# A change to a kernel

A Trainium2 kernel in Tile. Each change is traced through the code before it is run; then its result is given, and at the end why.

## The inputs

From the reference program:

~~~python
D_MODEL = 1024
BATCH = 1
SEQ = 512
DEPTH = 1
A_HEADS = 8
A_KV_HEADS = 2
A_HEAD_DIM = 64
WINDOW = 128
BLOCK = 128
B_HEADS = 8
B_NOPE_DIM = 64
B_ROPE_DIM = 32
B_V_DIM = 64
B_Q_RANK = 768
B_KV_RANK = 256
ROPE_THETA = 10000.0
N_GROUPS = 4
EXPERTS_PER_GROUP = 8
N_EXPERTS = N_GROUPS * EXPERTS_PER_GROUP
EXPERT_FF = 256
TOP_K_IN_GROUP = 2
LN_EPS = 1e-5
RMS_EPS = 1e-6
DEEPNORM_ALPHA = (2 * DEPTH) ** 0.25
DEEPNORM_BETA = (8 * DEPTH) ** -0.25
A_Q_COLS = A_HEADS * A_HEAD_DIM
A_KV_COLS = A_KV_HEADS * A_HEAD_DIM
A_WIDTH = A_HEADS * A_HEAD_DIM
B_WIDTH = B_HEADS * B_V_DIM
MIX_WIDTH = A_WIDTH + B_WIDTH
IN_SPLITS = (A_Q_COLS,
             A_Q_COLS + A_KV_COLS,
             A_Q_COLS + 2 * A_KV_COLS,
             A_Q_COLS + 2 * A_KV_COLS + B_Q_RANK,
             A_Q_COLS + 2 * A_KV_COLS + B_Q_RANK + B_KV_RANK)
IN_COLS = A_Q_COLS + 2 * A_KV_COLS + B_Q_RANK + B_KV_RANK + B_ROPE_DIM
NEG_BIG = -1e30
_drawn_inputs = setup_inputs
def setup_inputs(seed: int = 0) -> dict:
    key = jax.random.key(seed)
    ks = jax.random.split(key, 26)
    L, D = DEPTH, D_MODEL
    f32 = jnp.float32
    def nrm(k, shape, scale):
        return jax.random.normal(k, shape, f32) * scale
    offs = jax.random.randint(ks[1], (BATCH, 1), 0, 4096, dtype=jnp.int32)
    positions = jnp.arange(SEQ, dtype=jnp.int32)[None, :] + offs
    return {
        "x": nrm(ks[0], (BATCH, SEQ, D), 1.0),
        "positions": positions,
        "ln_emb_g": 1.0 + nrm(ks[2], (D,), 0.02),
        "ln_emb_b": nrm(ks[3], (D,), 0.02),
        "w_in": nrm(ks[4], (L, D, IN_COLS), D ** -0.5),
        "a_sink": nrm(ks[5], (L, A_HEADS), 1.0),
        "q_a_norm_g": 1.0 + nrm(ks[6], (L, B_Q_RANK), 0.02),
        "w_q_b": nrm(ks[7], (L, B_Q_RANK, B_HEADS * (B_NOPE_DIM + B_ROPE_DIM)), B_Q_RANK ** -0.5),
        "kv_a_norm_g": 1.0 + nrm(ks[8], (L, B_KV_RANK), 0.02),
        "w_kv_b": nrm(ks[9], (L, B_KV_RANK, B_HEADS * (B_NOPE_DIM + B_V_DIM)), B_KV_RANK ** -0.5),
        "out_norm_a_g": 1.0 + nrm(ks[10], (L, A_WIDTH), 0.02),
        "out_norm_b_g": 1.0 + nrm(ks[11], (L, B_WIDTH), 0.02),
        "w_out": nrm(ks[12], (L, MIX_WIDTH, D), MIX_WIDTH ** -0.5 * DEEPNORM_BETA),
        "ln_attn_g": 1.0 + nrm(ks[13], (L, D), 0.02),
        "ln_attn_b": nrm(ks[14], (L, D), 0.02),
        "w_group": nrm(ks[15], (L, D, N_GROUPS), D ** -0.5),
        "b_group": nrm(ks[16], (L, N_GROUPS), 0.01),
        "w_expert": nrm(ks[17], (L, D, N_EXPERTS), D ** -0.5),
        "b_expert": nrm(ks[18], (L, N_EXPERTS), 0.01),
        "w_gate": nrm(ks[19], (L, N_EXPERTS, D, EXPERT_FF), D ** -0.5),
        "w_up": nrm(ks[20], (L, N_EXPERTS, D, EXPERT_FF), D ** -0.5),
        "w_down": nrm(ks[21], (L, N_EXPERTS, EXPERT_FF, D), EXPERT_FF ** -0.5 * DEEPNORM_BETA),
        "ln_ffn_g": 1.0 + nrm(ks[22], (L, D), 0.02),
        "ln_ffn_b": nrm(ks[23], (L, D), 0.02),
    }
def setup_inputs(seed=0):
    import zlib
    import numpy as np
    out = dict(_drawn_inputs(seed))
    spreads = {}
    factors = {'a_sink': 8.0,
     'q_a_norm_g': 5.322,
     'kv_a_norm_g': 4.053,
     'out_norm_a_g': 42.89,
     'out_norm_b_g': 45.474,
     'b_group': 27.894,
     'b_expert': 8.0,
     'ln_ffn_g': 22.529,
     'ln_ffn_b': 23.212}
    for name, (base, spread) in spreads.items():
        noise = np.random.default_rng([zlib.crc32(name.encode()), seed]).standard_normal(out[name].shape)
        drawn = base * np.exp(spread * noise) if base else spread * noise
        out[name] = __import__('jax').numpy.asarray(drawn.astype(out[name].dtype))
    for name, factor in factors.items():
        out[name] = (out[name] * factor).astype(out[name].dtype)
    return out
~~~

## The kernel

This version passes the check below. Parts that the changes do not touch are left out, as marked.

~~~python
from collections import deque
from contextlib import ExitStack
import numpy as np
import concourse.bass as bass
import concourse.bacc as bacc
import concourse.tile as tile
from concourse.bass import ds
from concourse import mybir
from concourse.bass_utils import run_bass_kernel_spmd
F32 = mybir.dt.float32
F32R = mybir.dt.float32r
BF16 = mybir.dt.bfloat16
I32 = mybir.dt.int32
U32 = mybir.dt.uint32
AF = mybir.ActivationFunctionType
ALU = mybir.AluOpType
AX = mybir.AxisListType
P = 128
S = 512
D = 1024
NT = S // P
NK = D // P
H = 8
NE = 32
FF = 256
CAP = 64
NCOMB = 2
LN_EPS = 1e-5
RMS_EPS = 1e-6
ALPHA = 2.0 ** 0.25
BIG = 1e30
C_ID = 0
C_IOTA = C_ID + 128
C_TOK = C_IOTA + CAP
C_DESC = C_TOK + NT
C_CAPS = C_DESC + NE
C_KEEP = C_CAPS + 7
C_MASK = C_KEEP
C_TRI = C_MASK + 384
C_INVA = C_TRI + 128
C_INVB = C_INVA + 32
C_N = C_INVB + 16
# ... lines 43 to 58 left out
def f32v(ap):
    return ap.bitcast(F32)
def build(tc, A, out, dbg=None):
    nc = tc.nc
    V, SC, PO, PE, SY = nc.vector, nc.scalar, nc.gpsimd, nc.tensor, nc.sync
    top = ExitStack()
    def pool(stack, name, bufs=1, side="left", space=None):
        if space is None:
            return stack.enter_context(tc.tile_pool(name=name, bufs=bufs, side=side, reuse_waits="tile"))
        return stack.enter_context(tc.tile_pool(name=name, bufs=bufs, space=space, reuse_waits="tile"))
    def dump(name, ap):
        if dbg is not None and name in dbg:
            SY.dma_start(out=dbg[name], in_=ap)
    yd = nc.dram_tensor("moe_rows", (2 * S, D), F32, kind="Internal").ap()
    side = deque()
    def tick(width=1):
        for g in list(side)[:width]:
            try:
                next(g)
            except StopIteration:
                side.remove(g)
    with top:
# ... lines 81 to 83 left out
        z = [hp.tile([P, D], F32, name=f"z{t}") for t in range(NT)]
        Mb = [hp.tile([P, NE], BF16, name=f"Mb{t}") for t in range(NT)]
        cnti = hp.tile([P, NE // 2 + 1], I32, name="cnti")
        cmb = [hp.tile([P, NE, 3], F32R, name=f"cmb{t}") for t in range(NT)]
        posm = [hp.tile([P, NE], F32, name=f"posm{t}") for t in range(NT)]
        m1 = pool(top, "m1")
        qall = m1.tile([P, NT, H, P], F32R, name="qall", tag="gu2")
        kall = m1.tile([P, 2, 2, S], F32R, name="kall", tag="dn2")
        vas = ExitStack()
        vap = pool(vas, "va")
        va0 = vap.tile([P, NT, P], F32, name="va0")
# ... lines 95 to 101 left out
        cst = cp.tile([P, C_KEEP], F32, name="cst")
        xs = []
        def load_x(t):
            x_ = lp.tile([P, D], F32, name="xt", bufs=3)
            for i in range(2):
                SY.dma_start(out=x_[:, 512 * i:512 * i + 512], in_=A["x"][0, t * P:(t + 1) * P, 512 * i:512 * i + 512])
            xs.append(x_)
        def bvec(pl, src, n, name):
            t = pl.tile([P, n], F32, name=name)
            SY.dma_start(out=t, in_=src.partition_broadcast(P))
            return t
# ... lines 113 to 116 left out
        def chunk_load(pieces):
            n = sum(w for _, w in pieces)
            hs = []
            for kk in range(2):
                wf = wp.tile([P, 4, 512], F32, name="wf", bufs=2)
# ... lines 122 to 127 left out
                wh = wp.tile([P, 4, 512], F32R, name="wh", bufs=2)
                wl = wp.tile([P, 4, 512], F32R, name="wl", bufs=2)
# ... lines 130 to 132 left out
        ident = cst[:, C_ID:C_ID + P]
# ... lines 134 to 137 left out
        mhalf = cp.tile([P, 4], F32, name="mhalf")
        V.memset(mhalf, -0.5)
        def rsqrt(dst, src, mul, eps, post=None):
            n = dst.shape[-1]
            t = small.tile([P, n], F32, name="rsq_t")
            V.tensor_scalar(t, src, mul, eps, ALU.mult, ALU.add)
            if post is None:
                PO.tensor_tensor(dst, t, mhalf[:, :n], ALU.pow)
            else:
                t2 = small.tile([P, n], F32, name="rsq_t2")
                PO.tensor_tensor(t2, t, mhalf[:, :n], ALU.pow)
                V.tensor_scalar(dst, t2, post, None, ALU.mult)
        def ln_stats(src):
            st = small.tile([P, 2, 6], F32, name="ln_st")
            for i in range(2):
                V.bn_stats(st[:, i, :], src[:, 512 * i:512 * i + 512])
            mv = small.tile([P, 2], F32, name="ln_mv")
            V.bn_aggr(mv, st.rearrange("p a b -> p (a b)"))
            rs = small.tile([P, 1], F32, name="ln_rs")
            rsqrt(rs, mv[:, 1:2], 1.0, LN_EPS)
            return mv, rs
        def layer_norm(src, dst, g, b, tmp, parts=1):
            mv, rs = ln_stats(src)
            w = D // parts
            for i in range(parts):
                sl = slice(w * i, w * i + w)
                V.scalar_tensor_tensor(tmp[:, sl], src[:, sl], mv[:, 0:1], g[:, sl], ALU.subtract, ALU.mult)
                V.scalar_tensor_tensor(dst[:, sl], tmp[:, sl], rs, b[:, sl], ALU.mult, ALU.add)
        def split(src, hi, lo, ev=None):
            SC.copy(hi, src)
            (ev or V).tensor_tensor(lo, src, f32v(hi), ALU.subtract)
        def mm3(ps, ah, al, bh, bl, first, last):
            PE.matmul(ps, ah, bh, start=first, stop=False)
            PE.matmul(ps, ah, bl, start=False, stop=False)
            PE.matmul(ps, al, bh, start=False, stop=last)
        ps = pool(top, "ps", bufs=1, space=bass.MemoryType.PSUM)
        def pmm():
            return ps.tile([P, 512], F32, name="pmm", bufs=2)
        def pwo():
            return ps.tile([P, 512], F32, name="pwo", bufs=2)
        def ptr(dt=F32):
            return ps.tile([P, 512], dt, name="ptr", bufs=2)
        def pac():
            return ps.tile([P, 512], F32, name="pac", bufs=1)
        over = []
        def psd(kind):
            tag = {"sum": "pwo", "turn": "ptr" if over else "psd", "logit": "pac" if over else "psd"}.get(kind, "psd")
            return ps.tile([P, 512], F32, name="psd", tag=tag, bufs=2 if tag in ("ptr", "pwo") else 1)
        flip = [0]
        def pproj():
            flip[0] += 1
            return pwo() if flip[0] % 2 else pmm()
        hth = hpl.tile([P, NK, S], F32R, name="hth")
        htl = hpl.tile([P, NK, S], F32R, name="htl")
        chunks = []
        for t in range(NT):
# ... lines 194 to 197 left out
            tmp = lp.tile([P, D], F32, name="lnt")
# ... lines 199 to 212 left out
        cst2 = tp.tile([P, C_N - C_INVA], F32, name="cst2")
        SY.dma_start(out=cst2, in_=A["cst"][:, C_INVA:])
        posi = tp.tile([P, NT], I32, name="posi")
        SY.dma_start(out=posi, in_=A["positions"][0].rearrange("(t p) -> p t", p=P))
        posf = tp.tile([P, NT], F32, name="posf")
        V.tensor_copy(posf, posi)
        NF = 48
        ang = tp.tile([P, NT, NF], F32, name="ang")
# ... lines 221 to 223 left out
        kf = tp.tile([P, NT, NF], F32, name="kf")
        MAGIC = 12582912.0
# ... lines 226 to 234 left out
        hpi = tp.tile([P, 1], F32, name="hpi")
        V.memset(hpi, float(np.pi / 2))
        sn = tp.tile([P, NT, NF], F32, name="sn")
        cs = tp.tile([P, NT, NF], F32, name="cs")
        SC.activation(sn, ang, AF.Sin)
        V.scalar_tensor_tensor(ang, ang, -1.0, ang, ALU.mult, ALU.max)
        SC.activation(cs, ang, AF.Sin, bias=hpi, scale=-1.0)
        def rope_tab(o, n, mul, nm):
            ct = cqp.tile([P, NT, 2, n], F32, name=f"ct{nm}")
            st = cqp.tile([P, NT, 2, n], F32, name=f"st{nm}")
            for j in range(2):
                V.tensor_scalar(ct[:, :, j, :], cs[:, :, o:o + n], mul, None, ALU.mult)
                V.tensor_scalar(st[:, :, j, :], sn[:, :, o:o + n], mul if j else -mul, None, ALU.mult)
            return ct, st
# ... lines 249 to 251 left out
        def rope(dst, src, tab, t, nh, n, scr, scale=None):
            ct, st = tab
            w = 2 * n
            t1 = scr.tile([P, nh, w], F32, name="rp1")
            t2 = scr.tile([P, nh, w], F32, name="rp2")
# ... lines 257 to 272 left out
        rbias = cp.tile([P, 36], F32, name="rbias")
        SY.dma_start(out=rbias[:, 0:4], in_=A["b_group"][0].partition_broadcast(P))
        SY.dma_start(out=rbias[:, 4:36], in_=A["b_expert"][0].partition_broadcast(P))
        gq = cp.tile([P, 6], F32, name="gq")
        gkv = cp.tile([P, 2], F32, name="gkv")
        goa = cp.tile([P, 4], F32, name="goa")
        gob = cp.tile([P, 4], F32, name="gob")
# ... lines 280 to 283 left out
        identr = cqp.tile([P, P], F32R, name="identr")
        V.tensor_copy(identr, ident)
        zr = tp.tile([P, D], F32, name="zr")
# ... lines 287 to 290 left out
        cth = cqp.tile([P, 8, S], F32R, name="cth")
        ctl = cqp.tile([P, 8, S], F32R, name="ctl")
        ssq = [cqp.tile([P, 4], F32, name=f"ssq{t}") for t in range(NT)]
        rq = [cqp.tile([P, 2], F32, name=f"rq{t}") for t in range(NT)]
        krr = [cqp.tile([P, 32], F32, name=f"krr{t}") for t in range(NT)]
# ... lines 296 to 298 left out
        def chunk(ch):
            n, hs = ch
            for t in range(NT):
                pp = pproj()
                for k in range(NK):
                    wh, wl = hs[k // 4]
                    mm3(pp[:, :n], hth[:, k, t * P:(t + 1) * P], htl[:, k, t * P:(t + 1) * P],
                        wh[:, k % 4, :n], wl[:, k % 4, :n], k == 0, k == NK - 1)
                yield t, pp
        def low_rank(t, pp, kk):
            cq_ = scr.tile([P, 512], F32, name="cqt")
            SC.copy(cq_, pp)
            pt = ptr()
            for k in range(4):
                PE.transpose(pt[:, k * P:(k + 1) * P], cq_[:, k * P:(k + 1) * P], ident)
            o = (slice(None), slice(4 * kk, 4 * kk + 4), slice(t * P, (t + 1) * P))
            split(pt.rearrange("p (a b) -> p a b", a=4), cth[o], ctl[o])
        for t, pp in chunk(chunks[0]):
            jk = scr.tile([P, 512], BF16, name="junk")
            SC.activation(jk, pp, AF.Square, accum_out=ssq[t][:, 0:1])
            low_rank(t, pp, 0)
        for t, pp in chunk(chunk_load([(1280, 512)])):
            for j in range(2):
                jk = scr.tile([P, 512], BF16, name="junk")
# ... lines 323 to 328 left out
        for t, pp in chunk(chunk_load([(1792, 32), (512, 256)])):
            rope(krr[t].unsqueeze(1), pp[:, 0:32].unsqueeze(1), tabb, t, 1, 16, scr)
            kr_ = scr.tile([P, 2, 64], F32, name="kar")
            rope(kr_, pp[:, 32:160].rearrange("p (a b) -> p a b", a=2), tabk, t, 2, 32, scr)
            SC.copy(va0[:, t], pp[:, 160:288])
            k2 = scr.tile([P, 2, 2, 2, 64], F32R, name="ka2")
# ... lines 335 to 338 left out
            for i in range(4):
                PE.transpose(pt[:, i * P:(i + 1) * P],
                             k2[:, i // 2, i % 2].rearrange("p a b -> p (a b)"), identr)
            SC.copy(kah[:, :, t * P:(t + 1) * P],
                    f32v(pt[:, 0:256]).rearrange("p (a b) -> p a b", a=2))
            V.tensor_copy(kal[:, :, t * P:(t + 1) * P],
                          f32v(pt[:, 256:512]).rearrange("p (a b) -> p a b", a=2))
        for t, pp in chunk(chunk_load([(0, 512)])):
            qr_ = scr.tile([P, H, 64], F32, name="qar")
            rope(qr_, pp.rearrange("p (a b) -> p a b", a=H), tabq, t, H, 32, scr)
            q2 = scr.tile([P, H, 2, 64], F32R, name="qa2")
            split(qr_, q2[:, :, 0, :], q2[:, :, 1, :])
            for hh in range(2):
                pt = ptr(F32R)
                for i in range(4):
                    PE.transpose(pt[:, i * P:(i + 1) * P],
                                 q2[:, 4 * hh + i].rearrange("p a b -> p (a b)"), identr)
                (SC.copy if hh else V.tensor_copy)(
                    qa[t][:, 4 * hh:4 * hh + 4, :], f32v(pt).rearrange("p (a b) -> p a b", a=4))
        p1.close()
        bst = ExitStack()
        bp = pool(bst, "bkv")
        kth = bp.tile([96, H, S], F32R, name="kth")
        ktl = bp.tile([96, H, S], F32R, name="ktl")
        qth = bp.tile([96, H, S], F32R, name="qth")
        qtl = bp.tile([96, H, S], F32R, name="qtl")
        vb = [bp.tile([P, H, 64], F32, name=f"vb{t}") for t in range(NT)]
# ... lines 366 to 368 left out
        def wprep(dram, g, nk, c0, n):
            hi = w2.tile([P, 6, 384], F32R, name="w2h", bufs=1)
            lo = w2.tile([P, 6, 384], F32R, name="w2l", bufs=1)
            hi, lo = [x_.rearrange("p a b -> p (a b)")[:, :nk * n]
                      .rearrange("p (a b) -> p a b", a=nk) for x_ in (hi, lo)]
            for k in range(nk):
                wf = w2.tile([P, 512], F32, name="wf2", bufs=3)
                SY.dma_start(out=wf[:, :n], in_=dram[k * P:(k + 1) * P, c0:c0 + n])
                SC.activation(hi[:, k, :], wf[:, :n], AF.Copy, scale=g[:, k:k + 1])
                V.scalar_tensor_tensor(lo[:, k, :], wf[:, :n], g[:, k:k + 1], f32v(hi[:, k, :]),
                                       ALU.mult, ALU.subtract)
            return hi, lo
        def heads(src, hi, lo, c, t):
            pt = ptr()
            for i in range(4):
                PE.transpose(pt[:96, i * P:(i + 1) * P], src[:, i, :], ident)
            o = (slice(None), slice(4 * c, 4 * c + 4), slice(t * P, (t + 1) * P))
            split(pt[:96].rearrange("p (a b) -> p a b", a=4), hi[o], lo[o])
        for c in range(2):
            wh, wl = wprep(A["w_kv_b"][0], gkv, 2, 512 * c, 512)
            for t in range(NT):
                ts_ = slice(t * P, (t + 1) * P)
                kt_ = scr.tile([P, 4, 96], F32, name="ktok")
# ... lines 392 to 401 left out
        for c in range(2):
            wh, wl = wprep(A["w_q_b"][0], gq, 6, 384 * c, 384)
            for t in range(NT):
                ts_ = slice(t * P, (t + 1) * P)
                qt_ = scr.tile([P, 4, 96], F32, name="qtok")
# ... lines 407 to 417 left out
        woh = m2.tile([P, 4, D], F32R, name="wobh", tag="h2h")
        wol = m2.tile([P, 4, D], F32R, name="wobl", tag="gu0")
# ... lines 420 to 423 left out
        va = scr.tile([P, NT, P], F32, name="va", bufs=1)
        PO.tensor_copy(va, va0)
        mask = scr.tile([P, 384], F32, name="mask", bufs=1)
        SY.dma_start(out=mask, in_=A["cst"][:, C_MASK:C_MASK + 384])
        def wout(hi, lo, r0, g, stage):
            for k in range(4):
                wf = stage(k)
                SY.dma_start(out=wf, in_=A["w_out"][0, r0 + k * P:r0 + (k + 1) * P, :])
                SC.activation(hi[:, k, :], wf, AF.Copy, scale=g[:, k:k + 1])
                V.scalar_tensor_tensor(lo[:, k, :], wf, g[:, k:k + 1], f32v(hi[:, k, :]), ALU.mult, ALU.subtract)
            return hi, lo
        def finish(t, po, wo):
            woh, wol = wo
            oh = fin.tile([P, 4, P], F32R, name="aoh", bufs=2)
            ol = fin.tile([P, 4, P], F32R, name="aol", bufs=2)
            split(po.rearrange("p (a b) -> p a b", a=4), oh, ol)
            sq = fin.tile([P, 4, P], F32, name="asq")
            SC.activation(sq.rearrange("p a b -> p (a b)"), po, AF.Square)
            s1 = fin.tile([P, P], F32, name="asum")
            V.tensor_reduce(s1, sq.rearrange("p a b -> p b a"), AX.X, ALU.add)
            yield
            for c in range(2):
                pp = pwo()
                for k in range(4):
                    mm3(pp, oh[:, k, :], ol[:, k, :], woh[:, k, 512 * c:512 * c + 512],
                        wol[:, k, 512 * c:512 * c + 512], k == 0, k == 3)
                    if k == 1:
                        if c == 0:
                            sp = psd("sum")
                            PE.matmul(sp[:, 0:1], s1, iota1[:, 0:1], start=True, stop=True)
                            rr = small.tile([P, 1], F32, name="rr")
                            rsqrt(rr, sp[:, 0:1], 1.0 / 512, RMS_EPS)
# ... lines 456 to 459 left out
        def normed(pr, den, n, eng):
            rc = small.tile([P, 1], F32, name="rc")
            V.reciprocal(rc, den)
            eng.tensor_scalar(pr[:, :n], pr[:, :n], rc, None, ALU.mult)
            return pr
        def scores_b(t, h):
            sp = pmm()
            ts_ = slice(t * P, (t + 1) * P)
            mm3(sp, qth[:, h, ts_], qtl[:, h, ts_], kth[:, h, :], ktl[:, h, :], True, True)
            nm = small.tile([P, 1], F32, name="bnm")
            V.tensor_reduce(nm, sp, AX.X, ALU.max, negate=True)
            pr = scr.tile([P, S + 1], F32, name="pr", bufs=3)
            den = small.tile([P, 1], F32, name="den")
            SC.activation(pr[:, :S], sp, AF.Exp, bias=nm, accum_out=den)
            return normed(pr, den, S, V if h % 2 else PO)
        def scores_a(t, h):
            k0, k1 = max(0, t - 1), min(NT, t + 2)
            nk = (k1 - k0) * P
            mo = P if t == 0 else 0
            g = h // 4
            sp = pmm()
            PE.matmul(sp[:, :nk], qa[t][:, h, :], kah[:, g, k0 * P:k1 * P], start=True, stop=False)
            PE.matmul(sp[:, :nk], qa[t][:, h, :], kal[:, g, k0 * P:k1 * P], start=False, stop=True)
            sm = scr.tile([P, 385], F32, name="sm", bufs=2)
            nm = small.tile([P, 1], F32, name="anm")
            V.tensor_tensor_reduce(sm[:, :nk], sp[:, :nk], mask[:, mo:mo + nk], 1.0,
                                   nsink[:, h:h + 1], ALU.add, ALU.min, nm)
            PO.tensor_copy(sm[:, nk:nk + 1], nsink[:, h:h + 1])
            pr = scr.tile([P, S + 1], F32, name="pr", bufs=3)
            den = small.tile([P, 1], F32, name="den")
            SC.activation(pr[:, :nk + 1], sm[:, :nk + 1], AF.Exp, bias=nm, scale=-1.0, accum_out=den)
            return normed(pr, den, nk, V)
        def probs_t(pr, n, ev):
            pt = ptr()
            for k in range(n):
                PE.transpose(pt[:, k * P:(k + 1) * P], pr[:, k * P:(k + 1) * P], ident)
            pT = scr.tile([P, S], F32, name="pT", bufs=3)
            ev(pT[:, :n * P], pt[:, :n * P])
            return pT
        def attend(units, done, hook=lambda i: None, width=lambda i: 1, boost=lambda i: ExitStack(), evs=(SC.copy, V.tensor_copy)):
            prs, pts = {}, {}
            n = len(units)
            for i in range(n + 3):
                with boost(i):
# ... lines 504 to 508 left out
                    if i >= 4 and i % 2 == 0:
                        (t, h0, _, vfn, k0, nk), h1 = units[i - 4], units[i - 3][1]
                        if h0 == 0:
                            po = pac()
                        pp = pts.pop(i - 4), pts.pop(i - 3)
                        for k in range(nk):
# ... lines 515 to 521 left out
        wob = wout(woh, wol, 512, gob, lambda k: bp.tile([P, D], F32, name="wfo", bufs=2))
        attend([(t, h, scores_b, lambda k, h: vb[k][:, h, :], 0, NT) for t in range(NT) for h in range(H)],
               lambda t, po: side.append(finish(t, po, wob)))
        bst.close()
        vas.close()
        m4 = pool(top, "m4")
        m6 = pool(top, "m6")
        pieces = {0: (m2, m3), 1: (m4, m4), 2: (m1, m1), 3: (m6, m6)}
        def src(w, e):
            w = w[0, ds(e, 1)] if not isinstance(e, int) else w[0, e:e + 1]
            return w.rearrange("o (p k) f -> p (o k) f", p=P)
        def load_gu(e, slot):
            gu = pieces[slot][0].tile([P, 2, 8, FF], F32, name=f"w_gu{slot}", tag=f"gu{slot}")
            for k, nm in enumerate(("w_gate", "w_up")):
                SY.dma_start(out=gu[:, k], in_=src(A[nm], e))
            return gu
        def load_dn(e, slot):
            dn = pieces[slot][1].tile([P, 2, D], F32, name=f"w_dn{slot}", tag=f"dn{slot}")
            SY.dma_start(out=dn, in_=src(A["w_down"], e))
            return dn
        def load_pair(e0, slots):
            gu1 = load_gu(e0 + 1, slots[1])
            dn0, dn1 = [load_dn(e0 + i, slots[i]) for i in range(2)]
            gu0 = load_gu(e0, slots[0])
            return (gu0, dn0), (gu1, dn1)
        als = ExitStack()
        rp_ = pool(ats, "route", side="right")
        wop = pool(als, "woa")
        woah = wop.tile([P, 4, D], F32R, name="woah")
        woal = wop.tile([P, 4, D], F32R, name="woal")
        wf3 = m6.tile([P, 4, D], F32, name="wf3", tag="gu3")
        woa = wout(woah, woal, 0, goa, lambda k: wf3[:, k])
        lngb = m6.tile([P, 2, D], F32, name="lngb", tag="dn3")
        for i, nm in enumerate(("ln_attn_g", "ln_attn_b")):
            SY.dma_start(out=lngb[:, i], in_=A[nm][0].partition_broadcast(P))
        lg2, lb2 = lngb[:, 0], lngb[:, 1]
        wr = rp_.tile([P, NK, 36], F32, name="wr")
        SY.dma_start(out=wr[:, :, 0:4], in_=A["w_group"][0].rearrange("(k p) g -> p k g", p=P))
        SY.dma_start(out=wr[:, :, 4:36], in_=A["w_expert"][0].rearrange("(k p) g -> p k g", p=P))
        trif = rp_.tile([P, P], F32, name="trif")
        SY.dma_start(out=trif, in_=A["cst"][:, C_TRI:C_TRI + P])
        tri = rp_.tile([P, P], BF16, name="tri")
        V.tensor_copy(tri, trif)
        onesb = rp_.tile([P, P], BF16, name="onesb")
        V.memset(onesb, 1.0)
        def rt_(n, nm):
            return rp_.tile([P, n], F32, name=nm, bufs=2)
        def first(vals, n, mx, nm, other=None):
            c_ = rt_(n, f"fc{n}")
            V.scalar_tensor_tensor(c_, vals, mx, desc[:, NE - n:], ALU.is_equal, ALU.mult)
            m_ = rt_(1, f"fm{n}")
            V.tensor_reduce(m_, c_, AX.X, ALU.max)
            o_ = rt_(n, nm)
            if other is None:
                V.tensor_scalar(o_, c_, m_, None, ALU.is_equal)
            else:
                V.tensor_scalar(o_, c_, m_, other, ALU.is_lt, ALU.mult)
            return o_
        h2 = {}
        sel0, wk = [], []
        wait = 3
        def count(t):
            pc = psd("count")
            for u in range(t):
                PE.matmul(pc[:, 0:NE], onesb, Mb[u], start=(u == 0), stop=False)
            PE.matmul(pc[:, 0:NE], tri, Mb[t], start=(t == 0), stop=True)
            V.scalar_tensor_tensor(posm[t], pc[:, 0:NE], 1.0, Mb[t], ALU.add, ALU.mult)
        def finish_a(t, po):
            yield from finish(t, po, woa)
            if t == NT - 1:
                als.close()
                wk.append(pool(top, "work2", bufs=2))
            if t == 0:
                h2["h"] = m2.tile([P, NT, D], F32R, name="h2hi", tag="h2h")
            last = t == NT - 1
            dump(f"za{t}", z[t])
            mv, rs = ln_stats(z[t])
            if last:
                zt, hT = [[wk[0].tile([P, 512], F32, name=nm, tag="xT", bufs=8) for _ in range(2)] for nm in ("zt", "h2T")]
            else:
                zt = rp_.tile([P, 2, 512], F32, name="zt", bufs=1)
                hT = rp_.tile([P, 2, 512], F32, name="h2T", bufs=1)
                zt, hT = [[x_[:, i] for i in range(2)] for x_ in (zt, hT)]
            if t == 0:
                nb = small.tile([P, 1], F32, name="ln_nb")
                V.scalar_tensor_tensor(nb, mv[:, 0:1], -1.0, rs, ALU.mult, ALU.mult)
            for i in range(2):
                sl = slice(512 * i, 512 * i + 512)
                if t == 0:
                    SC.activation(zt[i], z[t][:, sl], AF.Identity, scale=rs, bias=nb)
                    V.tensor_tensor(zt[i], zt[i], lg2[:, sl], ALU.mult)
                    PO.tensor_tensor(zt[i], zt[i], lb2[:, sl], ALU.add)
                else:
                    V.scalar_tensor_tensor(zt[i], z[t][:, sl], mv[:, 0:1], lg2[:, sl], ALU.subtract, ALU.mult)
                    V.scalar_tensor_tensor(zt[i], zt[i], rs, lb2[:, sl], ALU.mult, ALU.add)
            h2l[t] = hp.tile([P, D], F32R, name=f"h2l{t}", tag=f"z{t}")
            for _ in range(wait):
                yield
            for i in range(2):
                pt = psd("turn")
                for k in range(4):
                    PE.transpose(pt[:, k * P:(k + 1) * P], zt[i][:, k * P:(k + 1) * P], ident)
                (V.tensor_copy if last and i else SC.copy)(hT[i], pt)
            for i in range(2):
                sl = slice(512 * i, 512 * i + 512)
                hh = h2["h"][:, t, sl]
                SC.copy(hh, zt[i])
                PO.tensor_tensor(h2l[t][:, sl], zt[i], f32v(hh), ALU.subtract)
            yield
            pl = psd("logit")
            for k in range(NK):
                PE.matmul(pl[:, 0:36], hT[k // 4][:, k % 4 * P:k % 4 * P + P], wr[:, k, :], start=(k == 0), stop=(k == NK - 1))
            lgt = rp_.tile([P, 36], F32, name="lgt", bufs=2)
            V.tensor_tensor(lgt, pl[:, 0:36], rbias, ALU.add)
            yield
            gl, el = lgt[:, 0:4], lgt[:, 4:36]
            gm = rt_(1, "gm")
            V.tensor_reduce(gm, gl, AX.X, ALU.max)
            G = first(gl, 4, gm, "G", -BIG)
# ... lines 641 to 645 left out
            mi = rp_.tile([P, 8], U32, name="mi", bufs=2)
# ... lines 647 to 664 left out
            SC.activation(e2, e2, AF.Exp)
            dn = rt_(1, "dn")
            V.scalar_tensor_tensor(dn, e2, 1.0, gs_, ALU.add, ALU.mult)
            w2 = rt_(2, "w2")
            V.reciprocal(w2[:, 0:1], dn)
            V.tensor_tensor(w2[:, 1:2], w2[:, 0:1], e2, ALU.mult)
            V.tensor_scalar(M2, iota1[:, :NE], mf[:, 1:2], None, ALU.is_equal)
            V.scalar_tensor_tensor(cmb[t][:, :, 0], M2, 512.0, toks[:, t:t + 1].to_broadcast([P, NE]),
                                   ALU.mult, ALU.add)
            wc = rt_(NE, "wc")
            V.tensor_scalar(wc, M1, w2[:, 0:1], None, ALU.mult)
            V.scalar_tensor_tensor(wc, M2, w2[:, 1:2], wc, ALU.mult, ALU.add)
            V.tensor_copy(cmb[t][:, :, 1], wc)
            V.tensor_tensor(cmb[t][:, :, 2], wc, f32v(cmb[t])[:, :, 1], ALU.subtract)
            if last:
                pn = psd("count")
# ... lines 681 to 684 left out
                ge_ = rp_.tile([P, NE // 2, 7], F32, name="pge", bufs=1)
# ... lines 686 to 691 left out
        def select(pos):
            sel = []
            for t in range(NT):
                n = pos[t].shape[-1]
                sl = wk[0].tile([P, 4, CAP], F32R, name="sel", bufs=8)
                V.tensor_tensor(sl[:, :n], pos[t].unsqueeze(2).to_broadcast([P, n, CAP]),
                                iota1.unsqueeze(1).to_broadcast([P, n, CAP]), ALU.is_equal)
                sel.append(sl.rearrange("p a b -> p (a b)")[:, :n * CAP])
            return sel
        def select_two(p):
            return select([posm[t][:, 2 * p:2 * p + 4] for t in range(NT)])
        def gather_first(sel, xT):
            pgs = [ps.tile([P, 2, 4 * CAP], F32, name="pg0", tag=tg, bufs=2) for tg in ("pmm", "pmm", "pwo", "pwo")]
            for ts in (range(NT - 1), (NT - 1,)):
                for j2, pg in enumerate(pgs):
                    for jj in range(2):
                        j = 2 * j2 + jj
                        for t in ts:
                            PE.matmul(pg[:, jj], h2["h"][:, t, j::8], sel[t], start=(t == 0 and jj == 0), stop=False)
                            PE.matmul(pg[:, jj], h2l[t][:, j::8], sel[t], start=False, stop=(t == NT - 1 and jj == 1))
            for j2, pg in enumerate(pgs):
                x_ = wk[0].tile([P, 2, 4 * CAP], F32, name="xT", bufs=8)
                (SC.copy if j2 % 2 else V.tensor_copy)(x_, pg)
                xT.append(x_)
        h2l = {}
        units = []
        for t in range(NT):
            k0, k1 = max(0, t - 1), min(NT, t + 2)
            units += [(t, h, scores_a, lambda k, h: va[:, k, 64 * (h // 4):64 * (h // 4) + 64], k0, k1 - k0)
                      for h in range(H)]
        def hook(i):
            if i == 12:
                h2["w0"] = load_pair(0, (0, 1))
                h2["gu3"] = load_gu(3, 3)
        attend(units, lambda t, po: side.append(finish_a(t, po)), hook, lambda i: 2,
               lambda i: tc.high_priority(200), (SC.copy, SC.copy))
        over.append(1)
        while side:
            tick(4)
# ... lines 731 to 734 left out
        m7 = pool(top, "m7", side="right")
        pieces.update({4: (m7, m7), 5: (m5, m5)})
        RING = 6
        def gather(sel, xT):
            n = sel[0].shape[-1]
            for j2 in range(4):
                x_ = wk[0].tile([P, 2, 4 * CAP], F32, name="xT", bufs=8)
                pg = ps.tile([P, 2, 4 * CAP], F32, name="p_g", tag="pmm", bufs=2)
                for jj in range(2):
                    j = 2 * j2 + jj
                    for t in range(NT):
                        PE.matmul(pg[:, jj, :n], h2["h"][:, t, j::8], sel[t], start=(t == 0), stop=False)
                        PE.matmul(pg[:, jj, :n], h2l[t][:, j::8], sel[t], start=False, stop=(t == NT - 1))
                (SC.copy if j2 % 2 else V.tensor_copy)(x_[:, :, :n], pg[:, :, :n])
                xT.append(x_)
                yield
        def places(sel, cm):
            pi = ps.tile([P, 512], F32, name="p_i", tag="psd", bufs=1)
            for t in range(NT):
                PE.matmul(pi[:, 0:6], sel[t], cm[t].rearrange("p a b -> p (a b)"), start=(t == 0), stop=(t == NT - 1))
            pis = wk[0].tile([P, 6], F32, name="pis", bufs=2)
            V.tensor_copy(pis, pi[:, 0:6])
            row = wk[0].tile([P, 1], F32, name="row", bufs=3)
            wsl = wk[0].tile([P, 1], F32, name="wsl", bufs=3)
            for i in range(2):
                hs = slice(64 * i, 64 * i + 64)
                V.tensor_copy(row[hs], pis[hs, 3 * i:3 * i + 1])
                V.tensor_tensor(wsl[hs], pis[hs, 3 * i + 1:3 * i + 2], pis[hs, 3 * i + 2:3 * i + 3], ALU.add)
            return row, wsl
        def rows(row):
            idx = wk[0].tile([P, 1], I32, name="idx", bufs=6)
            tt = wk[0].tile([P, 1], F32, name="idt", bufs=3)
            V.tensor_scalar(tt, row, 0.0, 4096.0, ALU.is_equal, ALU.mult)
            V.scalar_tensor_tensor(idx, row, -1.0, tt, ALU.add, ALU.add)
            return idx
        def hidden(xT, ws, q=0, meanwhile=lambda i: None):
            pg = ps.tile([P, 2, FF], F32, name="p_gu", tag="ptr", bufs=2)
            for j in range(8):
                for i in range(2):
                    PE.matmul(pg[64 * i:64 * i + 64], xT[j // 2][:, j % 2, 64 * (2 * q + i):64 * (2 * q + i) + 64],
                              ws[i][0][:, :, j, :], start=(j == 0), stop=(j == 7))
            hid = wk[0].tile([P, FF], F32, name="hid", bufs=1)
            SC.activation(hid, pg[:, 0, :], AF.Silu)
            V.tensor_tensor(hid, hid, pg[:, 1, :], ALU.mult)
            meanwhile(0)
            pt = ps.tile([P, 4, P], F32, name="p_t", tag="pac", bufs=1)
            for j in range(2):
                PE.transpose(pt[:, j, :], hid[:, j::2], ident)
            hT = wk[0].tile([P, 2, P], F32, name="hidT", bufs=1)
            V.tensor_copy(hT, pt[:, :2])
            meanwhile(1)
            return hT
        def down(hT, ws, put):
            for n in range(2):
                py = ps.tile([P, 512], F32, name="p_y", tag="pwo", bufs=2)
                for j in range(2):
                    for i in range(2):
                        PE.matmul(py[64 * i:64 * i + 64, :], hT[:, j, 64 * i:64 * i + 64],
                                  ws[i][1][:, j, 512 * n:512 * n + 512], start=(j == 0), stop=(j == 1))
                put(slice(512 * n, 512 * n + 512), py)
        def scatter(hT, ws, place, slot):
            y = pieces[slot][0].tile([P, D], F32, name="y", tag=f"gu{slot}")
            row, wsl = place
            idx = rows(row)
            def put(sl, py):
                if sl.start:
                    SC.mul(y[:, sl], py, wsl)
                else:
                    V.tensor_scalar(y[:, sl], py, wsl, None, ALU.mult)
            down(hT, ws, put)
            PO.indirect_dma_start(out=yd, out_offset=bass.IndirectOffsetOnAxis(ap=idx[:, :1], axis=0),
                                  in_=y, in_offset=None, bounds_check=2 * S - 1, oob_is_err=False)
        def slots(p):
            return (2 * p) % RING, (2 * p + 1) % RING
        NP = NE // 2
        ND = NP - NCOMB
        gu2, dn2 = load_gu(2, 2), load_dn(2, 2)
        gu5, dn5 = load_gu(5, 5), load_dn(5, 5)
        dn3 = load_dn(3, 3)
        dn4, gu4 = load_dn(4, 4), load_gu(4, 4)
        ws = {0: h2["w0"], 1: ((gu2, dn2), (h2["gu3"], dn3)), 2: ((gu4, dn4), (gu5, dn5))}
        with tc.manual_schedule(engines={PE.engine}):
            sel, xT = sel0, xT0
            for p in range(ND):
                q = p % 2
                if q == 0:
                    if p:
                        sel, xT = nsel, nxT
                    nsel, nxT = select_two(p + 2), []
                    g = gather(nsel, nxT)
                pl = places([s_[:, P * q:P * q + P] for s_ in sel], [cmb[t][:, 2 * p:2 * p + 2] for t in range(NT)])
                hT = hidden(xT, ws[p], q, lambda i: next(g))
                scatter(hT, ws[p], pl, slots(p)[0])
                if p + 3 < NP:
                    ws[p + 3] = load_pair(2 * p + 6, slots(p + 3))
        free = slots(ND - 1)
        nmax = nc.values_load(cnti[0:1, NP:NP + 1], min_val=0, max_val=S // CAP)
        with tc.If(nmax > 0):
            with tc.For_i(0, NP) as p_:
                more = nc.values_load(cnti[0:1, ds(p_, 1)], min_val=0, max_val=S // CAP)
                off = wk[0].tile([P, 1], F32, name="off", bufs=1)
                V.memset(off, 0.0)
                with tc.For_i(0, more) as r_:
                    V.tensor_scalar(off, off, float(CAP), None, ALU.add)
                    pos2, cmb2 = [], []
                    for t in range(NT):
                        a_ = wk[0].tile([P, 2], F32, name=f"pos2{t}", bufs=1)
                        V.tensor_copy(a_, posm[t][:, ds(p_ * 2, 2)])
                        V.tensor_scalar(a_, a_, off, None, ALU.subtract)
                        b_ = wk[0].tile([P, 2, 3], F32R, name=f"cmb2{t}", bufs=1)
                        V.tensor_copy(b_, f32v(cmb[t])[:, ds(p_ * 2, 2)])
                        pos2.append(a_)
                        cmb2.append(b_)
                    sel2 = select(pos2)
                    xT2 = []
                    for _ in gather(sel2, xT2):
                        pass
                    w_ = load_pair(p_ * 2, free)
                    scatter(hidden(xT2, w_), w_, places(sel2, cmb2), free[0])
        def ring(slot, part, shape, dt, nm):
            pl = pieces[slot][0 if part == "gu" else 1]
            return pl.tile(shape, dt, name=nm, tag=f"{part}{slot}")
        top.enter_context(tc.manual_schedule(engines={V.engine, SC.engine, SY.engine, PE.engine, PO.engine}))
        s0, s1 = free
        rows0 = ring(s0, "gu", [P, NT, D], F32, "rows0")
        rows1 = ring(s1, "gu", [P, NT, D], F32, "rows1")
        gb = ring(s0, "dn", [P, 2, D], F32, "gb3")
        for t in range(NT):
            for k, r in enumerate((rows0, rows1)):
                SY.dma_start(out=r[:, t], in_=yd[S * k + t * P:S * k + (t + 1) * P, :])
            if t == 0:
                for i, nm in enumerate(("ln_ffn_g", "ln_ffn_b")):
                    SY.dma_start(out=gb[:, i], in_=A[nm][0].partition_broadcast(P))
        ids = wk[0].tile([P, 4, P], F32R, name="ids", tag="xT", bufs=8)
        idr, iah, ial = [ids[:, i] for i in range(3)]
        V.tensor_copy(idr, ident)
        V.tensor_scalar(iah, ident, ALPHA, None, ALU.mult)
        V.scalar_tensor_tensor(ial, ident, ALPHA, f32v(iah), ALU.mult, ALU.subtract)
        def last_places(p, sel):
            se = [s_[:, P * (p % 2):P * (p % 2) + P] for s_ in sel]
            wsl = places(se, [cmb[t][:, 2 * p:2 * p + 2] for t in range(NT)])[1]
            pt = ps.tile([P, S], F32R, name="p_t", tag="pac", bufs=1)
            for t in range(NT):
                PE.transpose(pt[:, t * P:(t + 1) * P], se[t], idr)
            sT = wk[0].tile([P, S], F32R, name="sT", tag="xT", bufs=8)
            SC.copy(sT, f32v(pt))
            return sT, wsl
        def weighted(p, place, hT, y2):
            wsl = place[1]
            def put(sl, py):
                n = sl.start // 512
                SC.activation(y2[0][n], py, AF.Copy, scale=wsl)
                V.scalar_tensor_tensor(y2[1][n], py, wsl, f32v(y2[0][n]), ALU.mult, ALU.subtract)
            down(hT, ws[p], put)
            return place[0], y2
        def halves(t):
            return [[t[:, k, 512 * n:512 * n + 512] for n in range(2)] for k in range(2)]
        parts = []
        pzs = {}
        tags = {(0, 0): "pmm", (0, 1): "pmm", (1, 0): "psd", (1, 1): "ptr", (2, 0): "ptr", (2, 1): "pac",
                (3, 0): "pwo", (3, 1): "pwo"}
        def pz_res(t, n):
            tg = tags[t, n]
            pzs[t, n] = ps.tile([P, 512], F32, name="pz", tag=tg, bufs=1 if tg in ("psd", "pac") else 2)
            sl = slice(512 * n, 512 * n + 512)
            for k, (a_, b_) in enumerate(((iah, h2["h"][:, t]), (iah, h2l[t]), (ial, h2["h"][:, t]))):
                PE.matmul(pzs[t, n], a_, b_[:, sl], start=(k == 0), stop=False)
        def pz_part(t, n, i, last=False):
            sT, y2 = parts[i]
            for k in range(2):
                PE.matmul(pzs[t, n], sT[:, t * P:(t + 1) * P], y2[k][n], start=False, stop=last and k == 1)
        early = ((0, 0), (0, 1), (1, 0))
        sel, xT = nsel, nxT
        pls = [last_places(ND, sel), last_places(ND + 1, sel)]
        hT = hidden(xT, ws[ND], 0, lambda i: pz_res(*early[i]))
        y2 = ring(slots(ND)[0], "gu", [P, 2, D], F32R, "y2")
        parts.append(weighted(ND, pls[0], hT, halves(y2)))
        def meanwhile(i):
            if i:
                return
            pz_res(*early[2])
            for tn in early:
                pz_part(*tn, 0)
        hT = hidden(xT, ws[ND + 1], 1, meanwhile)
        y2 = ring(slots(ND + 1)[0], "gu", [P, 2, D], F32R, "y2")
        pz_res(1, 1)
        pz_part(1, 1, 0)
        parts.append(weighted(ND + 1, pls[1], hT, halves(y2)))
        for t in range(NT):
            for n in range(2):
# ... lines 925 to 934 left out
        st = [[small.tile([P, n], F32, name=f"st{t}{i}", bufs=1) for i, n in enumerate((2, 1, 1, 1, 1))] for t in range(NT)]
        for i in range(NT + 2):
            if i < NT:
                sm, nm, sq, rs, nb = st[i]
                for n in range(2):
                    rw = rows0[:, i, 512 * n:512 * n + 512]
                    V.tensor_tensor_reduce(rw, pzs[i, n], rw, 1.0, 0.0, ALU.add, ALU.add, sm[:, n:n + 1])
                V.tensor_scalar(nm, sm[:, 0:1], sm[:, 1:2], -1.0 / D, ALU.add, ALU.mult)
                jk = wk[0].tile([P, D], BF16, name="jk", tag="xT", bufs=8)
                SC.activation(jk, rows0[:, i], AF.Square, bias=nm, accum_out=sq)
            if 1 <= i <= NT:
                t = i - 1
                sm, nm, sq, rs, nb = st[t]
                rsqrt(rs, sq, 1.0 / D, LN_EPS)
                PO.tensor_tensor(nb, nm, rs, ALU.mult)
                for n in range(2):
                    sl = slice(512 * n, 512 * n + 512)
                    SC.activation(rows1[:, t, sl], rows0[:, t, sl], AF.Identity, scale=rs, bias=nb)
            if 2 <= i:
                t = i - 2
                for n in range(2):
                    sl = slice(512 * n, 512 * n + 512)
                    V.tensor_tensor(rows1[:, t, sl], rows1[:, t, sl], gb[:, 0, sl], ALU.mult)
                    (V if t == NT - 1 or n else PO).tensor_tensor(rows1[:, t, sl], rows1[:, t, sl], gb[:, 1, sl], ALU.add)
                    SY.dma_start(out=out[0, t * P:(t + 1) * P, sl], in_=rows1[:, t, sl])
_INS = ["x", "positions", "ln_emb_g", "ln_emb_b", "w_in", "a_sink", "q_a_norm_g", "w_q_b", "kv_a_norm_g", "w_kv_b",
        "out_norm_a_g", "out_norm_b_g", "w_out", "ln_attn_g", "ln_attn_b", "w_group", "b_group", "w_expert",
        "b_expert", "w_gate", "w_up", "w_down", "ln_ffn_g", "ln_ffn_b"]
def kernel(**inputs):
    nc = bacc.Bacc("TRN2", target_bir_lowering=False, num_devices=1)
    arrays, aps = {}, {}
    for name in _INS:
        a = np.ascontiguousarray(inputs[name])
        arrays[f"in_{name}"] = a
        aps[name] = nc.dram_tensor(f"in_{name}", a.shape, mybir.dt.from_np(a.dtype), kind="ExternalInput").ap()
    c = shape_constants()
    arrays["cst"] = c
    aps["cst"] = nc.dram_tensor("cst", c.shape, F32, kind="ExternalInput").ap()
    out = nc.dram_tensor("out", (1, S, D), F32, kind="ExternalOutput").ap()
# ... lines 974 to 978 left out
~~~

## The check

Each version is built for the chip and then run in the instruction-level simulator with its race detector on. The run must end, and the outputs must be finite and agree with the reference within bounds. A version can fail by a data race, a semaphore race, a deadlock, NaN or inf, wrong values, a read of memory that it has not written, or a refusal by the build. The simulator fills memory that was never written with NaN and refuses most reads of bytes that still belong to an earlier tile. Tile gives a tile its slot at its first write; tiles of one tag take their slots in the order in which the code first writes them, while other ready work may be reordered; a deadlock over slots is found when the kernel is built.

## Change 1, to the kernel above

~~~diff
--- before.py
+++ after.py
@@ -540,9 +540,8 @@
             SY.dma_start(out=dn, in_=src(A["w_down"], e))
             return dn
         def load_pair(e0, slots):
-            gu1 = load_gu(e0 + 1, slots[1])
+            gu0, gu1 = [load_gu(e0 + i, slots[i]) for i in range(2)]
             dn0, dn1 = [load_dn(e0 + i, slots[i]) for i in range(2)]
-            gu0 = load_gu(e0, slots[0])
             return (gu0, dn0), (gu1, dn1)
         als = ExitStack()
         rp_ = pool(ats, "route", side="right")
@@ -597,7 +596,7 @@
             dump(f"za{t}", z[t])
             mv, rs = ln_stats(z[t])
             if last:
-                zt, hT = [[wk[0].tile([P, 512], F32, name=nm, tag="xT", bufs=8) for _ in range(2)] for nm in ("zt", "h2T")]
+                zt, hT = [[wk[0].tile([P, 512], F32, name=nm, tag="xT", bufs=6) for _ in range(2)] for nm in ("zt", "h2T")]
             else:
                 zt = rp_.tile([P, 2, 512], F32, name="zt", bufs=1)
                 hT = rp_.tile([P, 2, 512], F32, name="h2T", bufs=1)
@@ -710,7 +709,7 @@
                             PE.matmul(pg[:, jj], h2["h"][:, t, j::8], sel[t], start=(t == 0 and jj == 0), stop=False)
                             PE.matmul(pg[:, jj], h2l[t][:, j::8], sel[t], start=False, stop=(t == NT - 1 and jj == 1))
             for j2, pg in enumerate(pgs):
-                x_ = wk[0].tile([P, 2, 4 * CAP], F32, name="xT", bufs=8)
+                x_ = wk[0].tile([P, 2, 4 * CAP], F32, name="xT", bufs=6)
                 (SC.copy if j2 % 2 else V.tensor_copy)(x_, pg)
                 xT.append(x_)
         h2l = {}
@@ -738,7 +737,7 @@
         def gather(sel, xT):
             n = sel[0].shape[-1]
             for j2 in range(4):
-                x_ = wk[0].tile([P, 2, 4 * CAP], F32, name="xT", bufs=8)
+                x_ = wk[0].tile([P, 2, 4 * CAP], F32, name="xT", bufs=6)
                 pg = ps.tile([P, 2, 4 * CAP], F32, name="p_g", tag="pmm", bufs=2)
                 for jj in range(2):
                     j = 2 * j2 + jj
@@ -792,8 +791,8 @@
                         PE.matmul(py[64 * i:64 * i + 64, :], hT[:, j, 64 * i:64 * i + 64],
                                   ws[i][1][:, j, 512 * n:512 * n + 512], start=(j == 0), stop=(j == 1))
                 put(slice(512 * n, 512 * n + 512), py)
-        def scatter(hT, ws, place, slot):
-            y = pieces[slot][0].tile([P, D], F32, name="y", tag=f"gu{slot}")
+        def scatter(hT, ws, place):
+            y = wk[0].tile([P, D], F32, name="y", bufs=1)
             row, wsl = place
             idx = rows(row)
             def put(sl, py):
@@ -822,9 +821,13 @@
                         sel, xT = nsel, nxT
                     nsel, nxT = select_two(p + 2), []
                     g = gather(nsel, nxT)
-                pl = places([s_[:, P * q:P * q + P] for s_ in sel], [cmb[t][:, 2 * p:2 * p + 2] for t in range(NT)])
-                hT = hidden(xT, ws[p], q, lambda i: next(g))
-                scatter(hT, ws[p], pl, slots(p)[0])
+                pl = []
+                def meanwhile(i):
+                    next(g)
+                    if i == 0:
+                        pl.append(places([s_[:, P * q:P * q + P] for s_ in sel], [cmb[t][:, 2 * p:2 * p + 2] for t in range(NT)]))
+                hT = hidden(xT, ws[p], q, meanwhile)
+                scatter(hT, ws[p], pl[0])
                 if p + 3 < NP:
                     ws[p + 3] = load_pair(2 * p + 6, slots(p + 3))
         free = slots(ND - 1)
@@ -850,7 +853,7 @@
                     for _ in gather(sel2, xT2):
                         pass
                     w_ = load_pair(p_ * 2, free)
-                    scatter(hidden(xT2, w_), w_, places(sel2, cmb2), free[0])
+                    scatter(hidden(xT2, w_), w_, places(sel2, cmb2))
         def ring(slot, part, shape, dt, nm):
             pl = pieces[slot][0 if part == "gu" else 1]
             return pl.tile(shape, dt, name=nm, tag=f"{part}{slot}")
@@ -865,7 +868,7 @@
             if t == 0:
                 for i, nm in enumerate(("ln_ffn_g", "ln_ffn_b")):
                     SY.dma_start(out=gb[:, i], in_=A[nm][0].partition_broadcast(P))
-        ids = wk[0].tile([P, 4, P], F32R, name="ids", tag="xT", bufs=8)
+        ids = wk[0].tile([P, 4, P], F32R, name="ids", tag="xT", bufs=6)
         idr, iah, ial = [ids[:, i] for i in range(3)]
         V.tensor_copy(idr, ident)
         V.tensor_scalar(iah, ident, ALPHA, None, ALU.mult)
@@ -876,7 +879,7 @@
             pt = ps.tile([P, S], F32R, name="p_t", tag="pac", bufs=1)
             for t in range(NT):
                 PE.transpose(pt[:, t * P:(t + 1) * P], se[t], idr)
-            sT = wk[0].tile([P, S], F32R, name="sT", tag="xT", bufs=8)
+            sT = wk[0].tile([P, S], F32R, name="sT", tag="xT", bufs=6)
             SC.copy(sT, f32v(pt))
             return sT, wsl
         def weighted(p, place, hT, y2):
@@ -940,7 +943,7 @@
                     rw = rows0[:, i, 512 * n:512 * n + 512]
                     V.tensor_tensor_reduce(rw, pzs[i, n], rw, 1.0, 0.0, ALU.add, ALU.add, sm[:, n:n + 1])
                 V.tensor_scalar(nm, sm[:, 0:1], sm[:, 1:2], -1.0 / D, ALU.add, ALU.mult)
-                jk = wk[0].tile([P, D], BF16, name="jk", tag="xT", bufs=8)
+                jk = wk[0].tile([P, D], BF16, name="jk", tag="xT", bufs=6)
                 SC.activation(jk, rows0[:, i], AF.Square, bias=nm, accum_out=sq)
             if 1 <= i <= NT:
                 t = i - 1
~~~

### Trace

1. The diff, hunk by hunk.
- `load_pair`: DMA order becomes gu0, gu1, dn0, dn1 instead of gu1, dn0, dn1, gu0. Tags `gu{slot}` and `dn{slot}` are unchanged.
- `finish_a`, last tile: four `zt`/`h2T` tiles of tag `xT`, bufs 8 to 6.
- `gather_first`: four `xT` tiles, bufs 6.
- `gather`: four `xT` tiles per call, bufs 6.
- `scatter`: `y` leaves tag `gu{slot}` for a new `wk[0]` tag `y`, bufs=1; the `slot` argument goes.
- Main loop: `places` moves into a `meanwhile` callback, run at i == 0 after `next(g)`; PSUM tag `psd`, tiles `pis`, `row`, `wsl`.
- Overflow loop: the `scatter` call loses its slot.
- `ids`, `sT` and `jk` of tag `xT`: bufs 6.

2. `load_pair`. In the hook, `load_pair(0, (0, 1))` now issues gu0 first. Tag `gu0` in m2 holds `wol` (`wobl`) until the B-side `finish` matmuls have read it. Could the load block something those matmuls need? They read `woh`/`wol`, `oh`/`ol` and `s1`, made by engines from tiles loaded before, and the constant `iota1`, loaded before too. The printed `finish` lines issue no DMA. In the main loop, `load_pair(2 * p + 6, slots(p + 3))` takes slots(p+3) = slots(p), since 2(p+3) mod 6 = 2p mod 6; for p=0 these are 0 and 1. gu0 and gu1 wait for the `hidden` matmuls of pair p, dn0 and dn1 for its `down` matmuls. All precede the call in code. The return tuple keeps its pairing. This place closes on the read positions.

3. Space in work2. `xT` tiles are 512 × 4 = 2048 bytes per partition; two fewer give back 4096. `y` is 1024 × 4 = 4096 with bufs=1. The net change is 0 bytes.

4. `y` with one buffer. Trip p=0: V writes columns 0:512, SC writes 512:1024, and the Pool indirect DMA reads `y`. Trip p=1 needs the slot again, so its first write waits for that DMA's completion. The DMA waits for `idx` and `y`, and for the earlier writes of `yd`; `idx` comes from `row`, which `places` made before `down`. Nothing of p=1 is needed, so the wait ends. In the overflow loop the same tile is written and drained per trip. Both halves are written before the DMA, so no unwritten bytes are read. Operand kinds are unchanged: PSUM `py` in, SBUF fp32 out, `wsl` as a [P,1] scalar.

5. `places` inside `hidden`. For p=0, q=0: PE does 16 matmuls into `p_gu`, then `meanwhile(0)` does `next(g)` (gather j2=0), then four `places` matmuls into `p_i`, then the `hid` transposes. `p_i` has tag `psd`, bufs 1; the previous reader is `V.tensor_copy(pis, pi[:, 0:6])`, earlier in code. V needs `hid` from SC and `p_gu`, both already issued. Does `pl[0]` exist when `scatter` takes it? `hidden` calls `meanwhile(0)` unconditionally, so the list has one element. The closure reads `p`, `q`, `sel` and `g` while the trip still holds them. Tag `sel` carries 4 current and 4 next tiles, with bufs=8; the next `select_two` comes two trips later, after the last `places` of the old ones. The callback closes.

6. `xT` at the start. Writes 1 to 4 are `zt`, `zt`, `h2T`, `h2T`; writes 5 to 8 come from `gather_first`. Writes 7 and 8 reuse slots of these `zt` and `h2T` tiles; the readers of `zt` are the turn transposes and the `SC.copy`/`PO.tensor_tensor` that make `h2["h"]` and `h2l[3]`, and those of `h2T` are the logit matmuls, whose results lead to `sel0`. The gather matmuls with t=3 already need those results before the copies. Its call site is left out, but this data dependence stands. Six slots are enough here.

7. `xT` in the main loop. At p=0, `xT0` holds 4 and the gather adds 2, giving 6. At p=1, the `hidden` matmuls that read the old four come before `meanwhile(0)` in the manual PE order; the third new tile then takes the first released slot. A middle pair of trips, p=6 and 7, is the same: 4+2, then 2 reused of 4. At p=12 and 13 (ND = 16 − 2 = 14), `select_two(14)` and its gather fill four tiles `nxT` for pairs 14 and 15. They are live when the loop ends.

8. `xT` in the overflow block. Who reads `nxT`, and when? After the block: `sel, xT = nsel, nxT`, then `hidden(xT, ws[ND], 0, ...)` and `hidden(xT, ws[ND + 1], 1, meanwhile)`. So four slots remain held throughout `with tc.If(nmax > 0)`. Inside, `for _ in gather(sel2, xT2): pass` writes four more tiles before `hidden(xT2, w_)` reads any. `hidden` is the first reader of xT2, and its j=0..7 matmuls need `xT[j // 2]` for all of 0..3. Demand is 4 + 4 = 8.
- With 8 slots: exactly enough, which explains the old constant.
- With 6 slots: j2=0 and j2=1 take the last two. The copy of j2=2 needs a third slot.
- Releasable candidates are `nxT`, whose last readers come after the If, and xT2[0]/xT2[1], whose reader `hidden(xT2, w_)` comes later and itself needs xT2[2] and xT2[3].

Could the scheduler pull the `nxT` readers ahead? An If block is scheduled as a discrete unit, and those readers follow it in code, in an order that is fixed on PE; the PE transposes before them and their callback need `ids`, of the same tag `xT` and first written after the block's tiles. Could the block be skipped because `nmax` is 0? The body is still traced and scheduled when the kernel is built, so slot allocation must succeed. Each of these waits depends on a later instruction behind the blocked write: a cycle over slots.

9. `xT` in the tail, checked independently. Before `hidden(xT, ws[ND], ...)` come `ids`, then `last_places(ND, sel)` and `last_places(ND + 1, sel)`, each with one `sT`. Live: 4 + 1 + 2 = 7 against 6. The second `SC.copy(sT, f32v(pt))` would wait for the `hidden` of pair 15 (last reader of `xT`), or for `ids` or the first `sT`, used by `pz_res` and `pz_part` later. SC, PE and V are under `manual_schedule` there, so SC must finish that copy before `SC.activation(hid, pg[:, 0, :], AF.Silu)` of pair 14. The PE transposes of that `hid` precede pair 15's matmuls. This is a second cycle, not avoidable by reordering.

10. `jk` of tag `xT` comes after the pz work, when `xT`, `ids` and `sT` are being released; it adds no fault.

11. Weighing. `y`, the moved `places` and the load order hold. Cutting tag `xT` to six slots holds in the steady loop but not in the overflow body (8 live) nor in the tail (7 live). The overflow body is met first, and both are certain on every schedule. No data is ever misread, because the allocation cannot proceed. The forecast is a deadlock over slots, found when the kernel is built.

Verdict before the run: it deadlocks (chance of passing: 2 in 100).

### Result

The version deadlocked.

~~~text
DeadlockException: Deadlock detected!
Tile xT_5549 (needed by I-5479, BassTileConditionalBlock from kernel.py::835) is waiting for a slot of tag 'xT' (without tag= or offset=, a tile's tag is its name) of pool 'work2' (bufs=6); only 4 of that tag's slots are held (by xT_5282, xT_5319, xT_5388, xT_5425), but this control-flow block can't start until as many are free as its body uses.
If the tiles on a line above must be live at the same time, raise bufs= for their tag or give some of them another tag.
  line 977, in kernel: with tile.TileContext(nc, schedule_with_timeline_sim=True) as tc:
~~~

## Trying a fix

Step 8 found it: `xT_5282`, `xT_5319`, `xT_5388` and `xT_5425` are the four `nxT` tiles, leaving 2 of `bufs=6` for the block's 4. Step 9's seventh tail tile needs a cure too. Packing half-width gathers and parking `ids` in idle `y` costs no space.

~~~diff
--- before.py
+++ after.py
@@ -738,5 +738,8 @@
             n = sel[0].shape[-1]
             for j2 in range(4):
-                x_ = wk[0].tile([P, 2, 4 * CAP], F32, name="xT", bufs=6)
+                c = j2 % (4 * CAP // n) * n
+                if c == 0:
+                    xt = wk[0].tile([P, 2, 4 * CAP], F32, name="xT", bufs=6)
+                x_ = xt[:, :, c:c + n]
                 pg = ps.tile([P, 2, 4 * CAP], F32, name="p_g", tag="pmm", bufs=2)
                 for jj in range(2):
@@ -745,5 +748,5 @@
                         PE.matmul(pg[:, jj, :n], h2["h"][:, t, j::8], sel[t], start=(t == 0), stop=False)
                         PE.matmul(pg[:, jj, :n], h2l[t][:, j::8], sel[t], start=False, stop=(t == NT - 1))
-                (SC.copy if j2 % 2 else V.tensor_copy)(x_[:, :, :n], pg[:, :, :n])
+                (SC.copy if j2 % 2 else V.tensor_copy)(x_, pg[:, :, :n])
                 xT.append(x_)
                 yield
@@ -869,5 +872,5 @@
                 for i, nm in enumerate(("ln_ffn_g", "ln_ffn_b")):
                     SY.dma_start(out=gb[:, i], in_=A[nm][0].partition_broadcast(P))
-        ids = wk[0].tile([P, 4, P], F32R, name="ids", tag="xT", bufs=6)
+        ids = wk[0].tile([P, 4, P], F32R, name="ids", tag="y", bufs=1)
         idr, iah, ial = [ids[:, i] for i in range(3)]
         V.tensor_copy(idr, ident)
~~~

In the overflow body n is 128, so two gathers share one 256-column tile: 4 + 2 = 6 slots. The main loop has n = 256 and keeps one tile each. In the tail, `nxT` and two `sT` make 6; `ids` takes 2048 of `y`'s 4096 bytes after the last scatter. Space is unchanged. The risk is a fault hidden behind the deadlock, perhaps in left-out lines; passing is likely. Chance of passing: 84 in 100.

The patched version passed the check.

The run confirms the forecast: with `bufs=6` kept, the packed gathers and `ids` in tag `y` pass, though the patched version was not run on a chip. The patch cures the fault for the check and keeps `y`, the moved `places` and the load order. The first write of `ids` now needs the slot of the last `y`, so it comes after the last scatter's read of that tile. The tail hunk was not tested alone.

## Why change 1 failed

The rule comes from the message, as it puts it for tag `xT`: this control-flow block can't start until as many of that tag's slots are free as its body uses. Tiles whose last readers cannot be moved ahead of the block count against it throughout. Before the change, 8 − 4 = 4 slots were free, exactly what the body used.

On a chip. The build stops while the instructions are being ordered, so no program exists and nothing reaches a chip.

The trace in hindsight. Step 8 decided it. One detail is false there: "j2=0 and j2=1 take the last two" does not happen, because the whole block waits to start with only 4 slots held. Step 5 has a false detail too: at p=0 no `p_i` has been made before, so the previous reader of tag `psd` is not `V.tensor_copy(pis, pi[:, 0:6])`; that holds from p=1 on.

Step 9's tail count, 4 + 1 + 2 = 7, agrees with the code. That deadlock was never reached, so no run shows it. In the patched version the tail holds 4 + 2 = 6, since `ids` has left the tag.

The result settles that the body is counted when the kernel is built, whatever `nmax` would be. The patched version keeps `y` with bufs=1, the moved `places` and the new load order, so those doubts are settled for what the simulator ran. Whether `nmax` was above 0 there is not shown, so the run need not have executed the overflow body, the only place where the gathers are packed. Step 6 rested partly on the left-out call site of `gather_first`.

To carry over. When bufs of a shared tag is lowered, count the tiles held across each control-flow block plus the slots that its body uses, and then count the tail, where `ids` and two `sT` joined four live `xT` tiles. A count of the steady loop alone, here 6, does not show the peak.
